# A change to a kernel

A Trainium2 kernel in raw Bass. Each change is traced through the code before it is run; then its result is given, and at the end why.

## The inputs

From the reference program:

~~~python
D_MODEL = 2048
BATCH = 1
SEQ = 256
DEPTH = 1
N_META = 16
RWKV_HEAD = 64
RWKV_HEADS = D_MODEL // RWKV_HEAD
RWKV_DIM = RWKV_HEADS * RWKV_HEAD
DECAY_LORA = 96
ICL_LORA = 96
GATE_LORA = 256
DECAY_SCALE = math.exp(-0.5)
GN_EPS = 64e-5
POOL_WINDOWS = (2, 4, 8, 16)
POOL_GROUPS = len(POOL_WINDOWS)
POOL_DIM = D_MODEL // 2
POOL_GROUP_DIM = POOL_DIM // POOL_GROUPS
N_BRANCHES = 2
RWKV_SPLITS = (RWKV_DIM, RWKV_DIM, RWKV_DIM, DECAY_LORA, ICL_LORA, GATE_LORA)
RWKV_COLS = sum(RWKV_SPLITS)
IN_COLS = RWKV_COLS + POOL_DIM + N_BRANCHES * D_MODEL
PEER_HEADS = 8
PEER_TOPK = 16
N_KEYS = 128
N_EXPERTS = N_KEYS * N_KEYS
PEER_KEY_DIM = 256
PEER_HALF = PEER_KEY_DIM // 2
PEER_BLOCK = 128
DN_ALPHA = (2.0 * DEPTH) ** 0.25
DN_BETA = (8.0 * DEPTH) ** -0.25
LN_EPS = 1e-5
kernel_name = 'hybrid_rwkv7_pool_peer_deepnorm'
_drawn_inputs = setup_inputs
def setup_inputs(seed: int = 0) -> dict:
    key = jax.random.key(seed)
    ks = iter(jax.random.split(key, 40))
    nrm = lambda shape, scale: jax.random.normal(next(ks), shape, jnp.float32) * scale
    uni = lambda shape, lo, hi: jax.random.uniform(next(ks), shape, jnp.float32, lo, hi)
    L, D = DEPTH, D_MODEL
    return {
        'x': nrm((BATCH, SEQ, D), 1.0),
        'meta_tokens': nrm((N_META, D), 1.0),
        'ln_in_g': 1.0 + nrm((D,), 0.05),
        'ln_in_b': nrm((D,), 0.05),
        'w_in': nrm((L, D, IN_COLS), D ** -0.5),
        'mu_shift': uni((L, RWKV_COLS), 0.0, 1.0),
        'w0': uni((L, RWKV_DIM), -4.0, 2.0),
        'w_w2': nrm((L, DECAY_LORA, RWKV_DIM), DECAY_LORA ** -0.5),
        'a0': nrm((L, RWKV_DIM), 0.5),
        'w_a2': nrm((L, ICL_LORA, RWKV_DIM), ICL_LORA ** -0.5),
        'w_g2': nrm((L, GATE_LORA, RWKV_DIM), GATE_LORA ** -0.5),
        'k_k': 0.85 + nrm((L, RWKV_DIM), 0.05),
        'k_a': 1.0 + nrm((L, RWKV_DIM), 0.05),
        'r_k': nrm((L, RWKV_HEADS, RWKV_HEAD), 0.1),
        'gn_g': 1.0 + nrm((L, RWKV_DIM), 0.05),
        'gn_b': nrm((L, RWKV_DIM), 0.05),
        'w_pool': nrm((L, POOL_GROUPS, POOL_GROUP_DIM, POOL_GROUP_DIM), POOL_GROUP_DIM ** -0.5),
        'pool_scale': 1.0 + nrm((L, POOL_DIM), 0.1),
        'b_gate': nrm((L, N_BRANCHES, D), 0.1),
        'w_branch_a': nrm((L, RWKV_DIM, D), RWKV_DIM ** -0.5),
        'w_branch_b': nrm((L, POOL_DIM, D), POOL_DIM ** -0.5),
        'w_out': nrm((L, D, D), DN_BETA * D ** -0.5),
        'ln1_g': 1.0 + nrm((L, D), 0.05),
        'ln1_b': nrm((L, D), 0.05),
        'w_q_peer': nrm((L, D, PEER_HEADS * PEER_KEY_DIM), D ** -0.5),
        'sub_keys': nrm((L, 2, N_KEYS, PEER_HALF), PEER_HALF ** -0.5),
        'u_table': nrm((L, N_EXPERTS, D), D ** -0.5),
        'v_table': nrm((L, N_EXPERTS, D), DN_BETA),
        'ln2_g': 1.0 + nrm((L, D), 0.05),
        'ln2_b': nrm((L, D), 0.05),
    }
def setup_inputs(seed=0):
    import zlib
    import numpy as np
    out = dict(_drawn_inputs(seed))
    spreads = {}
    factors = {}
    for name, (base, spread) in spreads.items():
        noise = np.random.default_rng([zlib.crc32(name.encode()), seed]).standard_normal(out[name].shape)
        drawn = base * np.exp(spread * noise) if base else spread * noise
        out[name] = __import__('jax').numpy.asarray(drawn.astype(out[name].dtype))
    for name, factor in factors.items():
        out[name] = (out[name] * factor).astype(out[name].dtype)
    return out
~~~

## The kernel

This version passes the check below. Parts that the changes do not touch are left out, as marked.

~~~python
import concourse.bass as bass
from concourse import mybir
from contextlib import ExitStack
import numpy as np
F32 = mybir.dt.float32
I32 = mybir.dt.int32
U32 = mybir.dt.uint32
F32R = mybir.dt.float32r
ALU = mybir.AluOpType
ACT = mybir.ActivationFunctionType
AX = mybir.AxisListType
P = 128
D = 2048
KT = D // P
META = 16
SEQ = 256
T = META + SEQ
TT = SEQ // P
HEAD = 64
PAIRS = D // P
CH = 64
NCH = 5
TP = NCH * CH
PAD = TP - T
DECAY_LORA = ICL_LORA = 96
GATE_LORA = 256
DECAY = float(np.exp(-0.5))
GN_EPS = 64e-5
LN_EPS = 1e-5
LORA0 = 3 * D
POOL0 = LORA0 + DECAY_LORA + ICL_LORA + GATE_LORA
# ... lines 32 to 41 left out
C_IOTA = C_LEV + 64 * (LEVELS - 1 + 1)
NCONST = C_IOTA + 16
# ... lines 44 to 61 left out
 V_OMR, V_OMK, V_OMV, V_W0H, V_A0H, V_KAH, V_KAC) = range(19)
NRAW, NVEC = 12, 19
class Core:
    def __init__(self, nc, ctx):
        self.nc, self.ctx, self.sems = nc, ctx, []
    def sem(self, name, kept=False):
        s = self.nc.alloc_semaphore(name)
        if not kept:
            self.sems.append(s)
        return s
# ... lines 72 to 75 left out
    def sb(self, name, shape, dt=F32, ctx=None, side="left"):
        return (ctx or self.ctx).enter_context(self.nc.sbuf_tensor(name, shape, dt, side=side))
    def ps(self, name, shape, ctx):
        return ctx.enter_context(self.nc.psum_tensor(name, shape, F32))
    def open_weights(self, w, ctx):
        half = [P, KT // 2, P]
        self.w_raw, self.w_high, self.w_rest = ([self.sb(f"{n}{i}", half, ctx=ctx) for i in range(3)] for n in ("w_half", "w_half_high", "w_half_rest"))
        self.s_raw = [self.sem(f"w_half{i}", kept=True) for i in range(3)]
        self.s_rounded, self.s_split, self.s_used = (self.sem(n, kept=True) for n in ("w_half_rounded", "w_half_split", "w_half_used"))
# ... lines 85 to 87 left out
        self.merge_at = len(self.halves)
# ... lines 89 to 91 left out
    def load_half(self, sp, g):
        src, h, c0 = self.halves[g]
        wait(sp, self.s_split, g - 2)
        sp.dma_start(self.w_raw[g % 3][:], src[:, h * KT // 2:(h + 1) * KT // 2, c0:c0 + P]).then_inc(self.s_raw[g % 3], 16)
    def round_half(self, act, g):
        wait(act, self.s_used, g - 2)
        act.wait_ge(self.s_raw[g % 3], 16 * (g // 3) + 16)
        self.nc.scalar.copy(self.w_high[g % 3][:].bitcast(F32R), self.w_raw[g % 3][:]).then_inc(self.s_rounded, 1)
    def rest_half(self, dve, g):
        dve.wait_ge(self.s_rounded, g + 1)
        rest_bits(self.nc.vector, self.w_rest[g % 3][:], self.w_raw[g % 3][:], self.w_high[g % 3][:]).then_inc(self.s_split, 1)
def wait(eng, sem, value):
    if not isinstance(value, int) or value > 0:
        eng.wait_ge(sem, value)
def leading_bits(nc, high, x):
    return nc.vector.tensor_copy(high.bitcast(F32R), x)
def rest_bits(eng, low, x, high):
    return eng.tensor_tensor(low.bitcast(F32R), x, high, ALU.subtract)
def split(nc, high, low, x):
    leading_bits(nc, high, x)
    nc.vector.drain()
    return rest_bits(nc.vector, low, x, high)
def product(nc, out, wts, x, start, stop):
    (wh, wl), (xh, xl) = wts, x
# ... lines 116 to 151 stand in the diff
            nc.gpsimd.memset(raw[:], 0.0).then_inc(s_zero, 1)
            nc.gpsimd.memset(k.mu_lora[:], 0.0).then_inc(s_zero, 1)
            pool.wait_ge(s_zero, 2)
            rows = [mu] + [w[n][0].rearrange("(r c) -> r c", c=P) for n in ("w0", "a0", "k_k", "k_a")]
            rows += [w["r_k"][0].rearrange("(r two) c -> r (two c)", two=2)]
            rows += [w[n][0].rearrange("(r c) -> r c", c=P) for n in ("gn_g", "gn_b")]
            rows += [w["b_gate"][0].rearrange("b (r c) -> (b r) c", c=P), w["pool_scale"][0].rearrange("(r c) -> r c", c=P)]
            at = 0
            for r in rows:
                done = 0
                while done < r.shape[0]:
# ... lines 163 to 279 stand in the diff
    ("r", 1), ("Z", 1), ("u", 1), ("lw", 0), ("sp", 3), ("f", 6), ("e", 0),
    ("s", 1), ("W", 1), ("r", 2), ("Z", 2), ("u", 2), ("la", 0), ("sp", 4), ("f", 6),
    ("s", 2), ("W", 2), ("r", 3), ("Z", 3), ("u", 3), ("lg", 0), ("sp", 5), ("f", 6),
    ("ex", 0), ("s", 3), ("W", 3), ("r", 4), ("Z", 4), ("u", 4), ("nm", 0), ("f", 6), ("e", 1),
    ("s", 4), ("W", 4), ("Z", 5), ("bo", 0), ("yc", 0), ("ahead", 0), ("f", 4),
# ... lines 285 to 290 left out
def rwkv_stage(k, w):
    nc = k.nc
    with ExitStack() as ctx:
        sb = lambda name, shape: k.sb(name, shape, ctx=ctx)
        two = lambda name, shape: [sb(f"{name}{i}", shape) for i in range(2)]
        three = lambda name, shape: [sb(f"{name}{i}", shape) for i in range(3)]
        HK = KT // 2
# ... lines 298 to 323 left out
        q = {n: k.sem(f"r_{n}") for n in names}
        n_zero = 9
        ones = k.const[:, C_ONES:C_ONES + P]
        turn = k.const[:, C_IST:C_IST + CH]
# ... lines 328 to 330 left out
        s_ps, y_ps = ch[1][:, 0:CH], ch[1][:, P:P + SEQ]
        def mask(c0, n):
            return k.const[:, c0:c0 + CH].rearrange("p (c t) -> p c t", c=1).to_broadcast((P, n, CH))
# ... lines 334 to 339 left out
        def chunks(i):
            return range(1 if (1 << i) >= META else 0, NCH)
# ... lines 342 to 345 left out
                    if name in units and 0 <= p < (PAIRS + 4 if name in STREAM else PAIRS):
                        units[name](i, p, p % 2)
        Wg = w["w_g2"][0].rearrange("(j p) c -> p j c", p=P)
        block = ctx.enter_context(nc.Block())
# ... lines 350 to 356 stand in the diff
                                 (wg2[:], Wg[:, :, b * P:(b + 1) * P])):
                    sp.dma_start(dst, src).then_inc(q["lora_w"], 16)
            for g in range(PAIRS * 6, k.merge_at + 3):
                k.load_half(sp, g)
        @block.gpsimd
        def _(pool):
            for t in (*r, *kx, *v, sg, am):
                nc.gpsimd.memset(t[:, 0:PAD], 0.0).then_inc(q["zero"], 1)
            nc.gpsimd.memset(eps[:], GN_EPS).then_inc(q["zero"], 1)
        @block.tensor
        def _(pe):
            at = [0]
            def f(n, b, par):
                for _ in range(n):
                    tile, kt = divmod(at[0], KT)
                    g, kh = divmod(at[0], HK)
                    if g == k.merge_at:
                        return
                    if kt == 0:
                        wait(pe, q["shifted"], tile - 1)
                    if kh == 0:
                        pe.wait_ge(k.s_split, g + 1)
# ... lines 379 to 383 left out
            def lw(_, p, par):
                wait(pe, q["lora_w"], p * 48 + 48)
                wait(pe, q["tok"], p * 2)
                wait(pe, q["bonr"], p)
                nc.tensor.matmul(low[:, 0:T], ww2[:], k.lora[0:DECAY_LORA, 0, :], start=True, stop=True).then_inc(q["lora_mm"], 1)
            def la(_, p, par):
                wait(pe, q["sig"], p * 3 + 1)
                nc.tensor.matmul(low[:, 0:T], wa2[:], k.lora[0:ICL_LORA, 1, :], start=True, stop=True).then_inc(q["lora_mm"], 1)
# ... lines 392 to 400 left out
            def bo(_, p, par):
                wait(pe, q["nroot"], p + 1)
                wait(pe, q["rk"], p + 1)
                nc.tensor.matmul(low[:, 0:SEQ], ones, rk[:, CH:TP], start=True, stop=True).then_inc(q["bonus"], 1)
# ... lines 405 to 488 left out
                wait(pe, q["sqr"], p + 1)
                nc.tensor.matmul(var_ps, ones, ysq[:], start=True, stop=True).then_inc(q["var"], 1)
            schedule({"f": f, "lw": lw, "la": la, "lg": lg, "nm": nm, "bo": bo, "gr": gr, "rb": rb, "rk": rk_, "t": t,
                      "Z": Z, "W": W_, "r": r_, "u": u_, "s": s_, "gm": gm, "gv": gv})
# ... lines 493 to 499 stand in the diff
                    return
                o = (V_OMR, V_OMK, V_OMV)[i]
                t = (r, kx, v)[i][par]
                if i == 0:
# ... lines 504 to 507 left out
                nc.scalar.activation(t[:, real], pr[(3 * p + i) % 2][:, 0:T], ACT.Copy, scale=cur[par][:, o:o + 1]).then_inc(q["own"], 1)
            def kn_(_, p, par):
                wait(act, q["shifted"], p * 3 + 3)
                wait(act, q["st"], p)
                nc.scalar.activation(kn[:], kx[par][:], ACT.Copy, scale=cur[par][:, V_KK:V_KK + 1])
                wait(act, q["norm"], p)
                nc.scalar.activation(sq[:], kx[par][:], ACT.Square, scale=cur[par][:, V_KK:V_KK + 1]).then_inc(q["ksq"], 1)
            def lw(_, p, par):
                wait(act, q["csum"], p)
                wait(act, q["lora_mm"], p * 3 + 1)
                nc.scalar.activation(sg[:, real], low[:, 0:T], ACT.Tanh, scale=0.5, bias=cur[par][:, V_W0H:V_W0H + 1]).then_inc(q["sig"], 1)
            def la(_, p, par):
                wait(act, q["st"], p)
                wait(act, q["lora_mm"], p * 3 + 2)
                nc.scalar.activation(am[:, real], low[:, 0:T], ACT.Tanh, scale=0.5, bias=cur[par][:, V_A0H:V_A0H + 1]).then_inc(q["sig"], 1)
            def lg(_, p, par):
                wait(act, q["done"], p - 2)
                wait(act, q["lora_mm"], p * 3 + 3)
                nc.scalar.copy(gate[p % 3][:], low[:, 0:SEQ]).then_inc(q["sig"], 1)
            def ex(_, p, par):
# ... lines 528 to 532 left out
                nc.scalar.activation(pm[:], csm[:], ACT.Exp, scale=-DECAY).then_inc(q["exps"], 1)
            def nm(_, p, par):
                wait(act, q["st"], p)
                wait(act, q["norm"], p + 1)
                nc.scalar.activation(rn[:], low[:, 0:TP], ACT.Sqrt).then_inc(q["nroot"], 1)
            def ab(_, p, par):
                wait(act, q["shifted"], p * 3 + 3)
                wait(act, q["tok"], p * 2)
                nc.scalar.copy(vst[:], c3(v[par][:])).then_inc(q["vst"], 1)
            def t(j, p, par):
                wait(act, q["tok_mm"], p * 2 + j + 1)
                n = min(8, 3 * NCH - 2 - 8 * j) * CH
                dst = tok[par][:].rearrange("p a b -> p (a b)")[:, 8 * j * CH:8 * j * CH + n]
                nc.scalar.copy(dst, low[:, 0:n]).then_inc(q["tok"], 1)
            def r_(c, p, par):
                wait(act, q["rhs"], p * 5 + c + 1)
                nc.scalar.copy(rhs[:], rhs_ps).then_inc(q["rhsc"], 1)
            def u_(c, p, par):
                wait(act, q["U"], p * 5 + c + 1)
                nc.scalar.copy(u[:], u_ps).then_inc(q["Uc"], 1)
            def y(_, p, par):
                wait(act, q["done"], p)
                wait(act, q["Yo"], p * 4 + 4)
                nc.scalar.copy(yc[:], y_ps).then_inc(q["Yc"], 1)
# ... lines 557 to 559 left out
            def gv(_, p, par):
                wait(act, q["done"], p)
                wait(act, q["var"], p + 1)
                nc.scalar.activation(rstd[:], var_ps, ACT.Sqrt, scale=1.0 / HEAD, bias=eps[:, 0:1]).then_inc(q["vsqrt"], 1)
            def ge(_, p, par):
                wait(act, q["y"], p + 1)
                nc.scalar.copy(k.ya_high[:, p, :].bitcast(F32R), yc[:]).then_inc(q["yhigh"], 1)
            wait(act, q["zero"], n_zero)
            schedule({"ahead": sp_, "sp": sp_, "e": e, "kn": kn_, "lw": lw, "la": la, "lg": lg, "ex": ex, "nm": nm, "ab": ab, "t": t, "r": r_, "u": u_,
                      "yc": y, "gm": gm, "gv": gv, "ge": ge})
        @block.vector
# ... lines 571 to 577 stand in the diff
                n.tensor_copy(cur[par][:], k.vec[:, :, p]).then_inc(q["rm"], 1)
            def e(i, p, par):
                tile = 3 * p + i
                if p >= PAIRS:
                    if tile < k.merge_at // 2:
                        dve.wait_ge(k.s_used, 2 * tile + 2)
                        n.tensor_copy(k.pool_in[:, tile - 3 * PAIRS, :], pr[tile % 2][:, 0:T]).then_inc(q["shifted"], 1)
                    return
                m = (V_MUR, V_MUK, V_MUV)[i]
                t = (r, kx, v)[i][par][:, PAD + 1:]
                wait(dve, q["own"], p * 3 + i + 1)
                n.scalar_tensor_tensor(out=t, in0=pr[tile % 2][:, 0:T - 1], scalar=cur[par][:, m:m + 1], in1=t,
                                       op0=ALU.mult, op1=ALU.add).then_inc(q["shifted"], 1)
            def la(_, p, par):
                wait(dve, q["sig"], p * 3 + 1)
                n.tensor_scalar(sg[:, real], sg[:, real], 0.5, 0.5, ALU.mult, ALU.add)
                d()
                n.tensor_tensor_scan(cs[:], k.const[:, C_SCAN:C_SCAN + TP], sg[:], 0.0, ALU.mult, ALU.add)
# ... lines 596 to 598 left out
                n.tensor_tensor(csm[:], cs[:], sg[:], ALU.subtract).then_inc(q["csum"], 1)
# ... lines 600 to 608 left out
            def bo(_, p, par):
                wait(dve, q["bonus"], p + 1)
                n.tensor_tensor(bon[p % 3][:], low[:, 0:SEQ], v[par][:, CH:TP], ALU.mult).then_inc(q["bonr"], 1)
# ... lines 612 to 641 left out
            def Z(i, p, par):
                wait(dve, q["Z"], p * 5 + i)
                c0 = chunks(i).start
                n.tensor_tensor(zs[:, c0:], c3(inv[0][:, c0 * CH:TP]), mask(C_LEV + CH * i, NCH - c0), ALU.mult).then_inc(q["Zst"], 1)
            def W_(i, p, par):
                c0 = chunks(i).start
                add = slice(c0 * CH, TP)
# ... lines 649 to 656 left out
            def s_(c, p, par):
                if c < NCH - 1:
# ... lines 659 to 661 left out
                    if c:
                        ins = n.scalar_tensor_tensor(out=new, in0=s_ps, scalar=end, in1=spc[:], op0=ALU.mult, op1=ALU.add)
                    else:
                        ins = n.tensor_scalar(new, s_ps, end, None, ALU.mult)
# ... lines 666 to 712 left out
def row_broadcast(v):
    return v.rearrange("(a d) -> a d", a=1).to_broadcast((P, D))
def merge_stage(k, w):
    nc = k.nc
    groups = len(POOL_WINDOWS)
    with ExitStack() as ctx:
        HK = KT // 2
# ... lines 720 to 722 left out
        ps = [[k.ps(f"merge_ps{i}{n}", [P, 512], ctx) for n in range(4)] for i in range(2)]
        wm, sums = k.pool_mix, k.pool_sums
        s_wm, s_pd, s_mix = k.sem("pool_wm"), k.sem("pool_d"), k.sem("pool_mixed")
# ... lines 726 to 728 left out
        block = ctx.enter_context(nc.Block())
# ... lines 730 to 732 left out
        def _(sp):
            for g in range(groups):
                sp.dma_start(wm[:, g, :, :], w["w_pool"][0, g].rearrange("(j p) d -> p j d", p=P)).then_inc(s_wm, 16)
            for g in range(first + 3, last):
                k.load_half(sp, g)
                if g == first + 12:
                    for i in range(2):
                        sp.dma_start(k.out_raw[i][:], w["w_out"][0].rearrange("(k p) c -> p k c", p=P)[:, 4 * i:4 * i + 4, 0:512]).then_inc(k.s_out_w[i], 16)
        @block.tensor
        def _(pe):
            def tile(m, n, xs):
                hs = [j for j, (o, _) in enumerate(parts) if o == n]
                for j in hs:
                    g = first + m * PARTS + j
                    pe.wait_ge(k.s_split, g + 1)
                    for kh in range(HK):
                        kt = parts[j][1] * HK + kh
# ... lines 750 to 752 left out
            def mix():
                pe.wait_ge(s_wm, 16 * groups)
                for g in range(groups):
                    pe.wait_ge(s_pd, g + 1)
                    for j in range(2):
                        for i in range(2):
                            mm = nc.tensor.matmul(mixed(2 * g + j), wm[:, g, i, j * P:(j + 1) * P], k.pool_in[:, 2 * g + i, META:T],
                                                  start=(i == 0), stop=(i == 1))
                        mm.then_inc(s_mix, 1)
# ... lines 762 to 775 left out
        def _(act):
            for m in range(KT):
                for j, (n, h) in enumerate(parts):
# ... lines 779 to 784 left out
                    if n < 2 and h == 1:
                        wait(act, s_done, m - 1)
                        act.wait_ge(k.s_used, g + 1)
                        nc.scalar.activation(gt[m % 2][:, n, :], ps[m % 2][n][:, 0:SEQ], ACT.Sigmoid,
                                             bias=k.vec[:, V_BG0 + n, m:m + 1]).then_inc(s_gate, 1)
                    if m == 0 and j == 3:
                        for y in range(2 * groups):
                            act.wait_ge(s_mix, y // 2 * 2 + 2)
                            nc.scalar.activation(k.ybT_high[:, y, :].bitcast(F32R), mixed(y), ACT.Copy,
                                                 scale=k.pool_scale[:, y:y + 1]).then_inc(s_yb_high, 1)
# ... lines 795 to 797 left out
        def _(dve):
            v = nc.vector
            def window(g):
                a = k.pool_in[:, 2 * g:2 * g + 2, :]
                x, size, c0, at = a, 1, 0, 0
                v.drain()
                while size < POOL_WINDOWS[g]:
# ... lines 805 to 807 left out
                    x, c0, size, at = y, c0 + size, 2 * size, 1 - at
# ... lines 809 to 838 left out
def out_stage(k, w):
    nc = k.nc
    NB = D // 512
    with ExitStack() as ctx:
        QK = KT // 4
        raw = k.out_raw
        wh, wt = ([k.sb(f"out_w{n}{i}", [P, QK, 512], ctx=ctx) for i in range(2)] for n in ("_high", "_rest"))
        gam, bet = (k.sb(f"ln1_{n}", [P, D], ctx=ctx)[:, :] for n in ("gamma", "beta"))
        stats, mv, rs = k.sb("ln1_stats", [P, TT, 4, 6], ctx=ctx), k.sb("ln1_mv", [P, TT, 2], ctx=ctx), k.sb("ln1_rs", [P, TT, 4], ctx=ctx)
        ps = [[k.ps(f"out_ps{i}{t}", [P, 512], ctx) for t in range(TT)] for i in range(2)]
        tp = [k.ps(f"out_turn{i}", [P, 512], ctx) for i in range(4)]
        s_w, s_gb = k.s_out_w, k.sem("out_gb")
        s_split, s_quarter = k.sem("out_split"), k.sem("out_quarter")
        s_mm = [k.sem("out_mm0"), k.sem("out_mm1")]
        s_ev = [k.sem("out_ev0"), k.sem("out_ev1")]
        s_var, s_rt, s_h, s_tp, s_tc = k.sem("ln1_var"), k.sem("ln1_root"), k.sem("ln1_h"), k.sem("ln1_turn"), k.sem("ln1_turned")
        W = w["w_out"][0].rearrange("(k p) c -> p k c", p=P)
        ident = k.const[:, C_ID:C_ID + P]
        block = ctx.enter_context(nc.Block())
        @block.sync
        def _(sp):
            for n in range(NB):
                for q4 in range(4):
                    if n == 0 and q4 < 2:
                        continue
                    wait(sp, s_split, 4 * n + q4 - 1)
                    sp.dma_start(raw[q4 % 2][:], W[:, q4 * QK:(q4 + 1) * QK, n * 512:(n + 1) * 512]).then_inc(s_w[q4 % 2], 16)
            sp.dma_start(gam, row_broadcast(w["ln1_g"][0])).then_inc(s_gb, 16)
            sp.dma_start(bet, row_broadcast(w["ln1_b"][0])).then_inc(s_gb, 16)
            for i in range(2):
                sp.wait_ge(s_split, 4 * NB - 1 + i)
                sp.dma_start(k.query_raw[i], w["w_q_peer"][0].rearrange("(k p) c -> p k c", p=P)[:, :, i * P:(i + 1) * P]).then_inc(k.s_query_w[i], 16)
        @block.tensor
        def _(pe):
            def step(m, first=False):
                for i in range(2):
                    if not first:
                        wait(pe, s_ev[i], m * TT)
                    for q4 in range(4):
                        wait(pe, s_split, m * 8 + 4 * i + q4 + 1)
                        for t in range(TT):
                            for kh in range(QK):
                                kt = q4 * QK + kh
# ... lines 882 to 928 left out
        def _(act):
            for t in range(TT):
                act.wait_ge(s_var, t + 1)
                nc.scalar.activation(rs[:, t, 2:3], rs[:, t, 1:2], ACT.Sqrt).then_inc(s_rt, 1)
            for t in range(TT):
                for q4 in range(4):
                    act.wait_ge(s_tp, t * 4 + q4 + 1)
                    nc.scalar.copy(k.h1T[:, 4 * q4:4 * q4 + 4, t * P:(t + 1) * P], tp[q4][:].rearrange("p (j t) -> p j t", t=P)).then_inc(s_tc, 1)
def route_peer_stage(k, w, out):
    nc = k.nc
    NEG = -3.0e38
# ... lines 940 to 946 left out
    with ExitStack() as ctx:
        sb = lambda name, shape, dt=F32: k.sb(name, shape, dt, ctx=ctx)
        wt = [k.query_raw, [sb(f"query_w1{i}", [P, KT, P]) for i in range(2)]]
# ... lines 950 to 965 left out
        gam, bet = sb("ln2_gamma", [P, D]), sb("ln2_beta", [P, D])
        y = sb("ln2_y", [P, D])
        stats, mv, rs = sb("ln2_stats", [P, 4, 6]), sb("ln2_mv", [P, 2]), sb("ln2_rs", [P, 4])
# ... lines 969 to 979 left out
        s_aid, s_gb, s_var, s_root, s_norm, s_out = k.sem("peer_aid"), k.sem("peer_gb"), k.sem("peer_var"), k.sem("peer_root"), k.sem("peer_norm"), k.sem("peer_out")
        W = w["w_q_peer"][0].rearrange("(k p) c -> p k c", p=P)
        ident = k.const[:, C_ID:C_ID + P]
# ... lines 983 to 990 left out
        block = ctx.enter_context(nc.Block())
        @block.sync
        def _(sp):
            sp.dma_start(keys[:], w["sub_keys"][0].rearrange("s k c -> k s c")).then_inc(s_key_in, 16)
            for h in range(1, HEADS):
                for i in range(2):
                    if h > 1:
                        sp.wait_ge(s_qmm, 2 * (h - 2) + i + 1)
                    col = (2 * h + i) * P
                    sp.dma_start(wt[h % 2][i][:], W[:, :, col:col + P]).then_inc(s_wq[h % 2][i], 16)
            sp.dma_start(gam[:], row_broadcast(w["ln2_g"][0])).then_inc(s_gb, 16)
            sp.dma_start(bet[:], row_broadcast(w["ln2_b"][0])).then_inc(s_gb, 16)
            for t in range(TT):
                for n in range(4):
                    sp.wait_ge(s_norm, 4 * t + n + 1)
                    sp.dma_start(out[0, t * P:(t + 1) * P, n * 512:(n + 1) * 512], y[:, n * 512:(n + 1) * 512]).then_inc(s_out, 16)
            sp.wait_ge(s_out, 16 * 4 * TT)
        @block.gpsimd
        def _(pool):
            for u in range(UNITS + 1):
                for i in range(UNIT):
                    if u < UNITS:
                        n = UNIT * u + i
                        t, h, j = place(n)
                        if t == 0 and j == 0:
                            pool.wait_ge(s_idx, h + 1)
                        if n >= RU:
                            pool.wait_ge(s_dot, n - RU + 1)
                        pool.indirect_dma_start(ur[n % RU][:], None, w["u_table"][0],
                                                bass.IndirectOffsetOnAxis(ap=k.idx[:, t, h, j:j + 1], axis=0)).then_inc(s_u[n % RU], 16)
                    for b in range(len(due(u))):
                        n = UNIT * due(u).start + len(due(u)) * i + b
                        t, h, j = place(n)
                        if n >= RV:
                            pool.wait_ge(s_added, n - RV + 1)
                        pool.indirect_dma_start(vr[n % RV][:], None, w["v_table"][0],
                                                bass.IndirectOffsetOnAxis(ap=k.idx[:, t, h, j:j + 1], axis=0)).then_inc(s_v[n % RV], 16)
        @block.tensor
        def _(pe):
# ... lines 1030 to 1033 left out
            def query(h, part, parts):
                for m in range(2 * KT * part // parts, 2 * KT * (part + 1) // parts):
                    i, kt = divmod(m, KT)
# ... lines 1037 to 1083 left out
        def _(act):
# ... lines 1085 to 1101 left out
            def root(t):
                act.wait_ge(s_var, t + 1)
                nc.scalar.activation(rs[:, 2:3], rs[:, 1:2], ACT.Sqrt).then_inc(s_root, 1)
# ... lines 1105 to 1135 left out
        def _(dve):
            v, d = nc.vector, nc.vector.drain
            v.tensor_scalar(aid[:], ident, ALPHA, None, ALU.mult).then_inc(s_aid, 1)
            def best16(value, index, values, left, where):
# ... lines 1140 to 1142 left out
                for o in where:
                    v.max_index(index(o)[:, 0:8], value(o)[:, 0:8], values(o))
                    ins = v.match_replace(left(o), value(o)[:, 0:8], values(o), NEG)
# ... lines 1146 to 1203 left out
            def finish(t):
# ... lines 1205 to 1210 left out
                norm_stats(nc, y[:, :], P, stats, mv, rs).then_inc(s_var, 1)
                dve.wait_ge(s_root, t + 1)
                dve.wait_ge(s_gb, 32)
                scale, p = rs[:, 2:3], rs[:, 3:4]
# ... lines 1215 to 1220 left out
                for n in range(4):
# ... lines 1222 to 1226 left out
                    v.tensor_tensor(y[:, c], y[:, c], bet[:, c], ALU.add).then_inc(s_norm, 1)
# ... lines 1228 to 1244 left out
def program(nc, w, out):
    ctx = ExitStack()
    with ctx:
        k = Core(nc, ctx)
        k.lora_tiles = ((LORA0, DECAY_LORA), (LORA0 + DECAY_LORA, ICL_LORA),
                        (POOL0 - GATE_LORA, P), (POOL0 - P, P))
        k.const = k.sb("constants", [P, NCONST])
        k.h = k.sb("h", [P, TT, D])
        k.vec = k.sb("vectors", [P, NVEC, PAIRS])
        k.pool_scale = k.sb("pool_scale_t", [P, POOL_DIM // P])
        k.mu_lora = k.sb("mu_lora", [P, 4])
        k.om_lora = k.sb("one_minus_mu_lora", [P, 4])
        k.idx = k.sb("experts", [P, TT, HEADS, TOPK], I32)
        k.gates = k.sb("gates", [P, TT, HEADS, TOPK])
        with ExitStack() as front:
# ... lines 1260 to 1271 stand in the diff
            k.release_sems()
            k.ybT = k.sb("ybT", [P, KT // 2, SEQ], ctx=front)
            k.ybT_high = k.sb("ybT_high", [P, KT // 2, SEQ], ctx=front)
            k.out_raw = [k.sb(f"out_w{i}", [P, 4, 512], side="right") for i in range(2)]
            merged = ExitStack()
            with ExitStack() as pool:
                k.pool_mix = k.sb("pool_mix", [P, len(POOL_WINDOWS), 2, 2 * P], ctx=pool, side="right")
                k.pool_sums = [k.sb(f"pool_sums{i}", [P, 2, T], ctx=pool, side="right") for i in range(2)]
            k.mT = k.sb("mergedT", [P, KT, SEQ], ctx=merged, side="right")
            k.mT_high = k.sb("mergedT_high", [P, KT, SEQ], ctx=merged, side="right")
            k.s_out_w = [k.sem(f"out_w{i}") for i in range(2)]
            k.query_raw = [x[:].rearrange("p a (b c) -> p (a b) c", c=P) for x in k.out_raw]
            k.s_query_w = [k.sem(f"query_w{i}") for i in range(2)]
            merge_stage(k, w)
        k.h1T = k.sb("h1T", [P, KT, SEQ])
# ... lines 1287 to 1289 left out
_INS = ["x", "meta_tokens", "ln_in_g", "ln_in_b", "w_in", "mu_shift", "w0", "w_w2", "a0", "w_a2", "w_g2", "k_k", "k_a", "r_k",
# ... lines 1291 to 1305 left out
~~~

## The check

Each version is built for the chip and then run in the instruction-level simulator with its race detector on. The run must end, and the outputs must be finite and agree with the reference within bounds. A version can fail by a data race, a semaphore race, a deadlock, NaN or inf, wrong values, a read of memory that it has not written, or a refusal by the build. The simulator fills memory that was never written with NaN and refuses most reads of bytes that still belong to an earlier tile.

## Change 1, to the kernel above

~~~diff
--- before.py
+++ after.py
@@ -116,36 +116,48 @@
     for n, (a, b) in enumerate(((wh, xh), (wh, xl), (wl, xh))):
         mm = nc.tensor.matmul(out, a.bitcast(F32R), b.bitcast(F32R), start=start and n == 0, stop=stop and n == 2)
     return mm
-def input_stage(k, w):
+def front_stage(k, w):
     nc = k.nc
     with ExitStack() as ctx:
-        xm = k.sb("x_meta", [META, D], ctx=ctx)
-        gam = k.sb("ln_in_gamma", [P, D], ctx=ctx)
-        bet = k.sb("ln_in_beta", [P, D], ctx=ctx)
-        raw = k.sb("raw_vectors", [P, 2, P], ctx=ctx)
-        stats = k.sb("ln_stats", [P, 3, 4, 6], ctx=ctx)
-        mv = k.sb("ln_mean_var", [P, 3, 2], ctx=ctx)
-        rs = k.sb("ln_rstd", [P, 3, 2], ctx=ctx)
-        tp = [k.ps(f"turn{i}", [P, 512], ctx) for i in range(4)]
-        pv = k.ps("turn_vectors", [P, 256], ctx)
-        s_zero, s_rest = k.sem("in_zero"), k.sem("in_rest")
-        s_x0, s_const, s_x, s_raw = k.sem("in_x0"), k.sem("in_const"), k.sem("in_x"), k.sem("in_raw")
-        s_gb, s_var, s_rstd, s_h = k.sem("in_gamma_beta"), k.sem("in_var"), k.sem("in_rstd"), k.sem("in_h")
-        s_turn, s_out, s_pv = k.sem("in_turned"), k.sem("in_evacuated"), k.sem("in_vectors_turned")
+        sb = lambda name, shape: k.sb(name, shape, ctx=ctx)
+        lraw, lhigh, lrest = (sb(f"lora_weights{n}", [P, KT, POOL0 - LORA0]) for n in ("", "_high", "_rest"))
+        turned = [sb(f"x_turned{i}", [P, KT, P]) for i in range(TT)]
+        meta_turned = sb("meta_turned", [P, KT, META])
+        raw, gb_raw, gb = sb("raw_vectors", [P, 2, P]), sb("ln_in_rows", [2 * KT, P]), sb("ln_in_vectors", [P, 2 * KT])
+        stats, mv, rs = sb("ln_stats", [P, 3, 4, 6]), sb("ln_mean_var", [P, 3, 2]), sb("ln_rstd", [P, 3, 2])
+        xm = turned[1][0:META].rearrange("p k t -> p (k t)")
+        gam, bet = (t[:].rearrange("p k t -> p (k t)") for t in turned)
+        tp = [k.ps(f"turn{i}", [P, 512], ctx) for i in range(3)]
+        pv = k.ps("turn_vectors", [P, 512], ctx)
+        pp = [k.ps(f"lora_project{i}", [P, T], ctx) for i in range(4)]
+        s_meta, s_x = k.sem("in_meta"), [k.sem("in_x0"), k.sem("in_x1")]
+        s_id, s_gb_raw, s_gb_turn, s_gb = k.sem("in_identity"), k.sem("in_ln_rows"), k.sem("in_ln_turned"), k.sem("in_ln_vectors")
+        s_const, s_zero, s_raw, s_pv, s_om = (k.sem(f"in_{n}") for n in ("const", "zero", "raw", "vectors_turned", "one_minus_mu"))
+        s_var, s_rstd, s_h = k.sem("in_var"), k.sem("in_rstd"), k.sem("in_h")
+        s_turn, s_meta_ev, s_ev, s_hT = k.sem("in_turned"), k.sem("in_meta_evacuated"), k.sem("in_evacuated"), k.sem("in_hT")
+        s_w, s_wround, s_wsplit = [k.sem(f"lora_w{g}") for g in range(4)], k.sem("lora_rounded"), k.sem("lora_split")
+        s_mm, s_own, s_mix, s_wide = k.sem("lora_projected"), k.sem("lora_own"), k.sem("lora_mixed"), k.sem("in_gamma_beta")
         ident = k.const[:, C_ID:C_ID + P]
-        tiles = [(xm[:, :], META, 0), (k.h[:, 0, :], P, META), (k.h[:, 1, :], P, META + P)]
+        tiles = [(xm, META), (k.h[:, 0, :], P), (k.h[:, 1, :], P)]
+        ORDER4 = (2, 3, 0, 1)
+        QK = KT // 4
         block = ctx.enter_context(nc.Block())
         @block.sync
         def _(sp):
-            sp.dma_start(k.h[:, 0, :], w["x"][0, 0:P, :]).then_inc(s_x0, 16)
-            sp.dma_start(k.h[:, 1, :], w["x"][0, P:SEQ, :]).then_inc(s_x, 16)
-            sp.dma_start(xm[:], w["meta_tokens"]).then_inc(s_x, 16)
-            sp.dma_start(gam[:], w["ln_in_g"].rearrange("(a d) -> a d", a=1).to_broadcast((P, D))).then_inc(s_gb, 16)
-            sp.dma_start(bet[:], w["ln_in_b"].rearrange("(a d) -> a d", a=1).to_broadcast((P, D))).then_inc(s_gb, 16)
-            sp.dma_start(k.const[:], w["consts"]).then_inc(s_const, 16)
+            for t in range(TT):
+                sp.dma_start(k.h[:, t, :], w["x"][0, t * P:(t + 1) * P, :]).then_inc(s_x[t], 16)
             src = w["w_in"][0].rearrange("(k p) c -> p k c", p=P)
             for g in range(4):
-                sp.dma_start(k.lora_raw[:, 4 * g:4 * g + 4, :], src[:, 4 * g:4 * g + 4, LORA0:POOL0]).then_inc(k.s_lora_w[g], 16)
+                sp.dma_start(lraw[:, QK * g:QK * g + QK, :], src[:, QK * g:QK * g + QK, LORA0:POOL0]).then_inc(s_w[g], 16)
+            for g in range(3):
+                k.load_half(sp, g)
+            sp.dma_start(k.const[:, P:NCONST], w["consts"][:, P:NCONST]).then_inc(s_const, 16)
+            for n, (dst, g) in enumerate(((gam, "ln_in_g"), (bet, "ln_in_b"))):
+                sp.wait_ge(s_hT, 4 * n + 5)
+                sp.dma_start(dst, row_broadcast(w[g])).then_inc(s_wide, 16)
+            for g in range(3, 6):
+                k.load_half(sp, g)
+            sp.wait_ge(s_const, 16)
         @block.gpsimd
         def _(pool):
             mu = w["mu_shift"][0, 0:3 * D].rearrange("(r c) -> r c", c=P)
@@ -163,117 +175,174 @@
                     n = min(r.shape[0] - done, P - at % P)
                     pool.dma_start(raw[at % P:at % P + n, at // P, :], r[done:done + n, :]).then_inc(s_raw, 16)
                     done, at = done + n, at + n
-            k.n_raw = at
             for i, (c0, n) in enumerate(k.lora_tiles):
                 pool.dma_start(k.mu_lora[0:n, i:i + 1], w["mu_shift"][0, c0:c0 + n].rearrange("(n a) -> n a", a=1)).then_inc(s_raw, 16)
         n_dma = 10 + len(k.lora_tiles)
+        @block.tensor
+        def _(pe):
+            pe.wait_ge(s_id, 16)
+            pe.wait_ge(s_gb_raw, 32)
+            nc.tensor.transpose(pv[:, 256:256 + 2 * KT], gb_raw[:], ident[0:2 * KT, 0:2 * KT]).then_inc(s_gb_turn, 1)
+            pe.wait_ge(s_h, 1)
+            for kt in range(KT):
+                mm = nc.tensor.transpose(tp[0][:, kt * META:(kt + 1) * META], xm[:, kt * P:(kt + 1) * P], ident[0:META, 0:META])
+            mm.then_inc(s_turn, 1)
+            for n in range(4 * TT):
+                t, q = divmod(n, 4)
+                pe.wait_ge(s_h, t + 2)
+                if n == 2:
+                    pe.wait_ge(s_meta_ev, 1)
+                if n > 2:
+                    pe.wait_ge(s_ev, n - 2)
+                for j in range(4):
+                    mm = nc.tensor.transpose(tp[(n + 1) % 3][:, j * P:(j + 1) * P], k.h[:, t, (4 * q + j) * P:(4 * q + j + 1) * P], ident)
+                mm.then_inc(s_turn, 1)
+            pe.wait_ge(s_raw, 16 * n_dma)
+            pe.wait_ge(s_gb, 1)
+            nc.tensor.transpose(pv[:, 0:P], raw[:, 0, :], ident)
+            nc.tensor.transpose(pv[:, P:2 * P], raw[:, 1, :], ident).then_inc(s_pv, 1)
+            def project(i, g):
+                c0, n = k.lora_tiles[i]
+                for kt in range(QK * g, QK * g + QK):
+                    mm = product(nc, pp[i][0:n, :], [x[:, kt, c0 - LORA0:c0 - LORA0 + n] for x in (lhigh, lrest)],
+                                 (k.hT_high[:, kt, :], k.hT[:, kt, :]), kt == 0, kt == KT - 1)
+                return mm
+            pe.wait_ge(s_hT, 1 + 4 * TT)
+            pe.wait_ge(s_wsplit, 1)
+            for i in ORDER4:
+                project(i, 0)
+            for i in ORDER4:
+                for g in range(1, 4):
+                    if i == ORDER4[0]:
+                        pe.wait_ge(s_wsplit, g + 1)
+                    mm = project(i, g)
+                mm.then_inc(s_mm, 1)
+        @block.scalar
+        def _(act):
+            act.dma_start(xm, w["meta_tokens"]).then_inc(s_meta, 16)
+            act.dma_start(k.const[:, 0:P], w["consts"][:, 0:P]).then_inc(s_id, 16)
+            for n, g in enumerate(("ln_in_g", "ln_in_b")):
+                act.dma_start(gb_raw[n * KT:(n + 1) * KT, :], w[g].rearrange("(r c) -> r c", c=P)).then_inc(s_gb_raw, 16)
+            def root(i):
+                n = tiles[i][1]
+                act.wait_ge(s_var, i + 1)
+                nc.scalar.activation(rs[0:n, i, 1:2], rs[0:n, i, 0:1], ACT.Sqrt).then_inc(s_rstd, 1)
+            root(0)
+            act.wait_ge(s_gb_turn, 1)
+            nc.scalar.copy(gb[:], pv[:, 256:256 + 2 * KT]).then_inc(s_gb, 1)
+            root(1)
+            act.wait_ge(s_gb, 1)
+            for n in range(4 * TT):
+                t, q = divmod(n, 4)
+                if n == 2:
+                    root(2)
+                act.wait_ge(s_turn, n + 2)
+                for j in range(4):
+                    kt = 4 * q + j
+                    ins = nc.scalar.activation(turned[t][:, kt, :], tp[(n + 1) % 3][:, j * P:(j + 1) * P], ACT.Identity,
+                                               scale=gb[:, kt:kt + 1], bias=gb[:, KT + kt:KT + kt + 1])
+                ins.then_inc(s_ev, 1)
+            for g in range(4):
+                act.wait_ge(s_w[g], 16)
+                nc.scalar.copy(lhigh[:, QK * g:QK * g + QK, :].bitcast(F32R), lraw[:, QK * g:QK * g + QK, :]).then_inc(s_wround, 1)
+            for g in range(3):
+                k.round_half(act, g)
+            def own(n):
+                i = ORDER4[n]
+                c = k.lora_tiles[i][1]
+                act.wait_ge(s_mm, n + 1)
+                nc.scalar.activation(k.lora[0:c, i, :], pp[i][0:c, :], ACT.Copy, scale=k.om_lora[0:c, i:i + 1]).then_inc(s_own, 1)
+            def curve(n, f):
+                i = ORDER4[n]
+                c = k.lora_tiles[i][1]
+                act.wait_ge(s_mix, n + 1)
+                nc.scalar.activation(k.lora[0:c, i, :], k.lora[0:c, i, :], f)
+            act.wait_ge(s_om, 1)
+            own(0)
+            own(1)
+            curve(0, ACT.Sigmoid)
+            curve(1, ACT.Sigmoid)
+            own(2)
+            curve(2, ACT.Tanh)
+            own(3)
         @block.vector
         def _(dve):
-            def rest_of_tile(i):
-                _, n, t0 = (tiles[1:] + tiles[:1])[i]
-                for q in range(4):
-                    g = 4 * i + q + 1
-                    dve.wait_ge(s_out, g)
-                    rest_bits(nc.vector, k.hT[:, 4 * q:4 * q + 4, t0:t0 + n], tp[q][:, 0:4 * n].rearrange("p (k t) -> p k t", k=4),
-                              k.hT_high[:, 4 * q:4 * q + 4, t0:t0 + n]).then_inc(s_rest, 1)
-            for i, (x, n, _) in enumerate(tiles[1:] + tiles[:1]):
-                if i < 2:
-                    dve.wait_ge((s_x0, s_x)[i], (16, 32)[i])
+            v, d = nc.vector, nc.vector.drain
+            def measure(i):
+                x, n = tiles[i]
                 for j in range(4):
-                    nc.vector.bn_stats(stats[0:n, i, j, :], x[:, 512 * j:512 * (j + 1)])
-                nc.vector.drain()
-                nc.vector.bn_aggr(mv[0:n, i, :], stats[0:n, i, :, :])
-                nc.vector.drain()
-                nc.vector.tensor_scalar(rs[0:n, i, 0:1], mv[0:n, i, 1:2], LN_EPS, None, ALU.add)
-                nc.vector.drain()
-                nc.vector.reciprocal(rs[0:n, i, 0:1], rs[0:n, i, 0:1]).then_inc(s_var, 1)
-            dve.wait_ge(s_gb, 32)
-            for i, (x, n, _) in enumerate(tiles[1:] + tiles[:1]):
-                if i:
-                    rest_of_tile(i - 1)
+                    v.bn_stats(stats[0:n, i, j, :], x[:, 512 * j:512 * (j + 1)])
+                d()
+                v.bn_aggr(mv[0:n, i, :], stats[0:n, i, :, :])
+                d()
+                v.tensor_scalar(rs[0:n, i, 0:1], mv[0:n, i, 1:2], LN_EPS, None, ALU.add)
+                d()
+                v.reciprocal(rs[0:n, i, 0:1], rs[0:n, i, 0:1]).then_inc(s_var, 1)
+            def centre(i):
+                x, n = tiles[i]
                 dve.wait_ge(s_rstd, i + 1)
-                nc.vector.tensor_scalar(x, x, mv[0:n, i, 0:1], rs[0:n, i, 1:2], ALU.subtract, ALU.mult)
-                nc.vector.drain()
-                nc.vector.tensor_tensor(x, x, gam[0:n, :], ALU.mult)
-                nc.vector.drain()
-                nc.vector.tensor_tensor(x, x, bet[0:n, :], ALU.add).then_inc(s_h, 1)
-            rest_of_tile(2)
+                v.tensor_scalar(x, x, mv[0:n, i, 0:1], rs[0:n, i, 1:2], ALU.subtract, ALU.mult).then_inc(s_h, 1)
+            def rounded(n):
+                t, q = divmod(n, 4)
+                own, at = slice(4 * q, 4 * q + 4), slice(META + t * P, META + (t + 1) * P)
+                dve.wait_ge(s_ev, n + 1)
+                v.tensor_copy(k.hT_high[:, own, at].bitcast(F32R), turned[t][:, own, :])
+                d()
+                rest_bits(v, k.hT[:, own, at], turned[t][:, own, :], k.hT_high[:, own, at]).then_inc(s_hT, 1)
+            dve.wait_ge(s_meta, 16)
+            measure(0)
+            dve.wait_ge(s_x[0], 16)
+            measure(1)
+            centre(0)
+            centre(1)
+            dve.wait_ge(s_x[1], 16)
+            measure(2)
+            dve.wait_ge(s_gb, 1)
+            dve.wait_ge(s_turn, 1)
+            wide = lambda c: gb[:, c * KT:(c + 1) * KT].rearrange("p (k a) -> p k a", a=1).to_broadcast((P, KT, META))
+            v.tensor_tensor(meta_turned[:], tp[0][:, 0:KT * META].rearrange("p (k t) -> p k t", t=META), wide(0), ALU.mult).then_inc(s_meta_ev, 1)
+            d()
+            v.tensor_tensor(meta_turned[:], meta_turned[:], wide(1), ALU.add)
+            centre(2)
+            d()
+            v.tensor_copy(k.hT_high[:, :, 0:META].bitcast(F32R), meta_turned[:])
+            d()
+            rest_bits(v, k.hT[:, :, 0:META], meta_turned[:], k.hT_high[:, :, 0:META]).then_inc(s_hT, 1)
+            for n in range(4 * TT):
+                rounded(n)
+            for g in range(4):
+                dve.wait_ge(s_wround, g + 1)
+                rest_bits(v, lrest[:, QK * g:QK * g + QK, :], lraw[:, QK * g:QK * g + QK, :], lhigh[:, QK * g:QK * g + QK, :]).then_inc(s_wsplit, 1)
             dve.wait_ge(s_pv, 1)
-            nc.vector.tensor_copy(k.vec[:, 0:8, :], pv[:, 0:P].rearrange("p (v r) -> p v r", r=16))
-            nc.vector.tensor_copy(k.vec[:, 8:NRAW, :], pv[:, P:P + 64].rearrange("p (v r) -> p v r", r=16))
-            nc.vector.tensor_copy(k.pool_scale[:], pv[:, P + 64:P + 72])
-            nc.vector.drain()
-            nc.vector.tensor_scalar(k.vec[:, V_OMR:V_OMV + 1, :], k.vec[:, V_MUR:V_MUV + 1, :], -1.0, 1.0, ALU.mult, ALU.add)
-            nc.vector.tensor_scalar(k.vec[:, V_W0H:V_A0H + 1, :], k.vec[:, V_W0:V_A0 + 1, :], 0.5, None, ALU.mult)
-            nc.vector.tensor_scalar(k.vec[:, V_KAH, :], k.vec[:, V_KA, :], 0.5, None, ALU.mult)
-            nc.vector.tensor_scalar(k.vec[:, V_KAC, :], k.vec[:, V_KA, :], -0.5, 1.0, ALU.mult, ALU.add)
-            nc.vector.tensor_scalar(k.om_lora[:], k.mu_lora[:], -1.0, 1.0, ALU.mult, ALU.add)
-        @block.scalar
-        def _(act):
-            for i, (_, n, _) in enumerate(tiles[1:] + tiles[:1]):
-                act.wait_ge(s_var, i + 1)
-                nc.scalar.activation(rs[0:n, i, 1:2], rs[0:n, i, 0:1], ACT.Sqrt).then_inc(s_rstd, 1)
-            g = 0
-            for i, (_, n, t0) in enumerate(tiles[1:] + tiles[:1]):
-                for q in range(4):
-                    g += 1
-                    act.wait_ge(s_turn, g)
-                    nc.scalar.copy(k.hT_high[:, 4 * q:4 * q + 4, t0:t0 + n].bitcast(F32R),
-                                   tp[(g - 1) % 4][:, 0:4 * n].rearrange("p (k t) -> p k t", k=4)).then_inc(s_out, 1)
-        @block.tensor
-        def _(pe):
-            pe.wait_ge(s_const, 16)
-            pe.wait_ge(s_raw, 16 * n_dma)
-            nc.tensor.transpose(pv[:, 0:P], raw[:, 0, :], ident)
-            nc.tensor.transpose(pv[:, P:2 * P], raw[:, 1, :], ident).then_inc(s_pv, 1)
-            g = 0
-            for i, (x, n, _) in enumerate(tiles[1:] + tiles[:1]):
-                pe.wait_ge(s_h, i + 1)
-                for q in range(4):
-                    g += 1
-                    if g > 4:
-                        pe.wait_ge(s_rest, g - 4)
-                    for j in range(4):
-                        mm = nc.tensor.transpose(tp[(g - 1) % 4][:, j * n:(j + 1) * n],
-                                                 x[:, (4 * q + j) * P:(4 * q + j + 1) * P], ident[0:n, 0:n])
-                    mm.then_inc(s_turn, 1)
-def lora_stage(k, w):
-    nc = k.nc
-    with ExitStack() as ctx:
-        raw = k.lora_raw
-        wh, wt = (k.sb(f"lora_weights{n}", [P, KT, POOL0 - LORA0], ctx=ctx) for n in ("_high", "_rest"))
-        pp = [k.ps(f"lora_project{i}", [P, T], ctx) for i in range(len(k.lora_tiles))]
-        s_w, s_split = k.s_lora_w, k.sem("lora_split")
-        s_mm, s_own, s_mix = k.sem("lora_projected"), k.sem("lora_own"), k.sem("lora_mixed")
-        block = ctx.enter_context(nc.Block())
-        @block.tensor
-        def _(pe):
-            for g in range(4):
-                pe.wait_ge(s_split, g + 1)
-                for i, (c0, n) in enumerate(k.lora_tiles):
-                    for kt in range(4 * g, 4 * g + 4):
-                        mm = product(nc, pp[i][0:n, :], [x[:, kt, c0 - LORA0:c0 - LORA0 + n] for x in (wh, wt)],
-                                     (k.hT_high[:, kt, :], k.hT[:, kt, :]), kt == 0, kt == KT - 1)
-                    if g == 3:
-                        mm.then_inc(s_mm, 1)
-        @block.vector
-        def _(dve):
-            for g in range(4):
-                dve.wait_ge(s_w[g], 16)
-                split(nc, *(x[:, 4 * g:4 * g + 4, :] for x in (wh, wt, raw))).then_inc(s_split, 1)
-            for i, (_, n) in enumerate(k.lora_tiles):
-                dve.wait_ge(s_own, i + 1)
-                nc.vector.scalar_tensor_tensor(out=k.lora[0:n, i, 1:T], in0=pp[i][0:n, 0:T - 1], scalar=k.mu_lora[0:n, i:i + 1],
-                                               in1=k.lora[0:n, i, 1:T], op0=ALU.mult, op1=ALU.add).then_inc(s_mix, 1)
-        @block.scalar
-        def _(act):
-            for i, (_, n) in enumerate(k.lora_tiles):
-                act.wait_ge(s_mm, i + 1)
-                nc.scalar.activation(k.lora[0:n, i, :], pp[i][0:n, :], ACT.Copy, scale=k.om_lora[0:n, i:i + 1]).then_inc(s_own, 1)
-            for i, f in ((0, ACT.Tanh), (2, ACT.Sigmoid), (3, ACT.Sigmoid)):
-                act.wait_ge(s_mix, i + 1)
-                n = k.lora_tiles[i][1]
-                nc.scalar.activation(k.lora[0:n, i, :], k.lora[0:n, i, :], f)
+            v.tensor_copy(k.vec[:, 0:8, :], pv[:, 0:P].rearrange("p (v r) -> p v r", r=16))
+            v.tensor_copy(k.vec[:, 8:NRAW, :], pv[:, P:P + 64].rearrange("p (v r) -> p v r", r=16))
+            v.tensor_copy(k.pool_scale[:], pv[:, P + 64:P + 72])
+            v.tensor_scalar(k.om_lora[:], k.mu_lora[:], -1.0, 1.0, ALU.mult, ALU.add).then_inc(s_om, 1)
+            d()
+            v.tensor_scalar(k.vec[:, V_OMR:V_OMV + 1, :], k.vec[:, V_MUR:V_MUV + 1, :], -1.0, 1.0, ALU.mult, ALU.add)
+            v.tensor_scalar(k.vec[:, V_W0H:V_A0H + 1, :], k.vec[:, V_W0:V_A0 + 1, :], 0.5, None, ALU.mult)
+            v.tensor_scalar(k.vec[:, V_KAH, :], k.vec[:, V_KA, :], 0.5, None, ALU.mult)
+            v.tensor_scalar(k.vec[:, V_KAC, :], k.vec[:, V_KA, :], -0.5, 1.0, ALU.mult, ALU.add)
+            for g in range(3):
+                k.rest_half(dve, g)
+            def mix(n):
+                i = ORDER4[n]
+                c = k.lora_tiles[i][1]
+                dve.wait_ge(s_own, n + 1)
+                v.scalar_tensor_tensor(out=k.lora[0:c, i, 1:T], in0=pp[i][0:c, 0:T - 1], scalar=k.mu_lora[0:c, i:i + 1],
+                                       in1=k.lora[0:c, i, 1:T], op0=ALU.mult, op1=ALU.add).then_inc(s_mix, 1)
+            def residual(g, op, t):
+                v.tensor_tensor(k.h[:, t, :], k.h[:, t, :], g, op)
+            dve.wait_ge(s_wide, 32)
+            dve.wait_ge(s_turn, 1 + 4 * TT)
+            residual(gam, ALU.mult, 0)
+            mix(0)
+            residual(gam, ALU.mult, 1)
+            mix(1)
+            residual(bet, ALU.add, 0)
+            mix(2)
+            residual(bet, ALU.add, 1)
+            mix(3)
 ORDER = (
     ("sp", 1), ("cv", 0), ("gr", 0), ("r", 0), ("t", 0), ("sp", 2), ("f", 6),
     ("u", 0), ("rb", 0), ("s", 0), ("rk", 0), ("t", 1), ("kn", 0), ("f", 6),
@@ -350,7 +419,7 @@
         @block.sync
         def _(sp):
             for b in range(PAIRS):
-                for u in range(6):
+                for u in range(6 if b else 0):
                     k.load_half(sp, b * 6 + u)
                 wait(sp, q["lora_mm"], b * 3)
                 for dst, src in ((ww2[:], w["w_w2"][0][:, b * P:(b + 1) * P]), (wa2[:], w["w_a2"][0][:, b * P:(b + 1) * P]),
@@ -493,7 +562,7 @@
         @block.scalar
         def _(act):
             def sp_(u, b, par):
-                if b * 6 + u < k.merge_at + 3:
+                if 3 <= b * 6 + u < k.merge_at + 3:
                     k.round_half(act, b * 6 + u)
             def e(i, p, par):
                 if p >= PAIRS:
@@ -571,7 +640,7 @@
         def _(dve):
             d, n = nc.vector.drain, nc.vector
             def sp_(u, b, par):
-                if b * 6 + u < k.merge_at + 3:
+                if 3 <= b * 6 + u < k.merge_at + 3:
                     k.rest_half(dve, b * 6 + u)
             def cv(_, p, par):
                 d()
@@ -1260,12 +1329,8 @@
             k.hT = k.sb("hT", [P, KT, T], ctx=front)
             k.hT_high = k.sb("hT_high", [P, KT, T], ctx=front)
             k.lora = k.sb("lora", [P, 4, T], ctx=front)
-            with ExitStack() as early:
-                k.lora_raw = k.sb("lora_weights", [P, KT, POOL0 - LORA0], ctx=early)
-                k.s_lora_w = [k.sem(f"lora_w{g}") for g in range(4)]
-                input_stage(k, w)
-                lora_stage(k, w)
             k.open_weights(w, front)
+            front_stage(k, w)
             k.ya_high, k.ya_rest = (k.sb(f"yaT_{n}", [P, KT, SEQ], ctx=front) for n in ("high", "rest"))
             k.pool_in = k.sb("pool_in", [P, POOL_DIM // P, T], ctx=front)
             rwkv_stage(k, w)
~~~

### Trace

1. The hunks, in order.
 - `input_stage` and `lora_stage` become one `front_stage`. It holds three [P,16,448] lora weight buffers, `turned[0..1]` (also `xm`, `gam`, `bet`), `meta_turned`, `gb_raw`, `gb`, three `tp` banks, `pv` and four `pp` tensors, plus about 29 semaphores.
 - Sync now loads halves 0 to 5. PE, ACT and DVE are rewritten. `k.n_raw` goes.
 - In `rwkv_stage`, the loads of b=0 are dropped, and rounding and splitting start at half 3.
 - In `program`, `open_weights` moves ahead of `front_stage`.

2. Space. `hT` and `hT_high` take 34816 B, `lora` 4352, the nine half buffers 36864, `h` 16384 and `vec` 1216.
 - Stage: 3·28672 = 86016, `turned` 16384, `meta_turned` 1024, `raw` 1024, `gb_raw` 512, `gb` 128, the statistics 336, giving 105424.
 - Small persistent tensors take 2112. The sum is 201168 B, against about 212,800 usable, so about 11,600 B remain for `constants`.
 - `NCONST` rests on left-out lines. It would have to exceed about 2900 columns to fail, and the visible parts suggest far fewer.

3. PSUM. `tp` is three full banks and `pv` one. `pp` is 4 × 1088 B, and at one bank each the total is exactly eight. Do two engines meet in a bank? `own(0)` reads `pp[2]` after `s_mm` 1, while PE writes `pp[3]`. With a bank each these are separate. The allocator's padding is not printed; unpadded, `pp[1]` would cross a bank, both here and in `lora_stage`, which had the same four shapes.

4. `tp` slots. Meta fills `tp[0]`, columns 0:256.
 - n=0 uses `tp[1]` and n=1 uses `tp[2]`. n=2 uses `tp[0]` after `s_meta_ev` 1, which the DVE multiply that reads it posts.
 - n=3 uses `tp[1]` after `s_ev` 1, n=5 uses `tp[0]` after `s_ev` 3, and n=7 uses `tp[2]` after `s_ev` 5, the evacuation of n=4. Each wait names the last reader.

5. Cycle between engines? DVE `centre(1)` needs `s_rstd` 2. ACT reaches `root(1)` after `s_gb_turn`, which PE posts first from DMA data alone. DVE `centre(2)` needs `s_rstd` 3, and ACT calls `root(2)` at n=2 after evacuating n=0 and 1, which need only `s_h` 2. PE n=4 needs `s_h` 3, from `centre(2)`. No cycle.

6. Aliases. `xm` is partitions 0:16 of `turned[1]`. ACT first writes `turned[1]` at n=4, after `s_turn` 6, so the meta transposes are done, and they followed `centre(0)`. `gam` lands on `turned[0]` after `s_hT` 5 (meta plus `rounded(0..3)`), and `bet` on `turned[1]` after `s_hT` 9. Both last readers have finished.

7. Constants. ACT loads columns 0:P under `s_id`, and `ident` starts at `C_ID`, whose value is left out; the name `in_identity` fits `C_ID` = 0. The rest is awaited by `sp.wait_ge(s_const, 16)` before the block ends. `pv[:, 256:288]` is read by ACT, which posts `s_gb`, and PE waits for that before writing `pv[:, 0:P]`.

8. Vectors. `s_raw` reaches 16·14 before PE posts `s_pv`. DVE waits for `s_pv` before reading `mu_lora`. ACT waits `s_om` before `om_lora`. The derived vectors read `k.vec` behind `d()`.

9. Halves. Loads 0 to 2 wait for nothing. Load 3 waits `s_split` 1, load 5 waits `s_split` 3, all posted by `rest_half` here. Sync sends `gam` and `bet` before these waits, so `s_wide` 32 arrives. In `rwkv_stage`, half 3 waits `s_raw[0]` 32 and `s_used` 1, and load 6 waits `s_split` 4. Counts continue correctly, since these semaphores are kept.

10. Lora products. PE does group 0 of tiles 2, 3, 0, 1, then groups 1 to 3 of each. Every accumulation has its own `pp`, with start at kt=0 only. The curves are Sigmoid for tiles 2 and 3 and Tanh for tile 0, as before.

11. The DVE tail is the new read-modify-write of `k.h`. Against PE it is guarded: `s_turn` 9 covers all transposes. Next, DVE against itself. The order is gam·h0, mix(0), gam·h1, mix(1), bet+h0, mix(2), bet+h1, mix(3). Is the write of `residual(gam, ALU.mult, 0)` complete before `residual(bet, ALU.add, 0)` reads the same 2048 columns? There is no `d()` in this tail.

12. The waits in between are `s_own` 1 and `s_own` 2. ACT runs `own(0)`, `own(1)`, and only then `curve(0)` with `s_mix` 1. So `s_own` 2 depends on `s_mm` 2 and `s_om`, neither of which follows gam·h0. No semaphore carries its completion back to DVE.

13. The h1 pair differs. Before bet+h1, `mix(2)` waits `s_own` 3. `own(2)` follows `curve(1)`, which waited `s_mix` 2, posted by `mix(1)` after gam·h1. Queue order of DVE completions then covers h1, but only h1.

14. Does distance close the h0 pair? The Trainium skill's VectorE page says queue order alone does not make a same-engine read after write safe, though one intervening DVE op removed the measured staleness. On silicon, three large ops would likely hide it, and the values would be right. A detector that asks for a drain or semaphore is not satisfied by that. The same function puts `d()` after `centre(2)` although that op already stands between writer and reader, and ACT waits on its own `s_gb` although `root(1)` stands between.

15. Remaining DVE pairs: `rounded` has `d()` between copy and `rest_bits`, the meta path has one after each step, and `measure` has three. `gb` broadcast over 16 columns is an ordinary SBUF operand beside one PSUM operand, so it is legal.

16. Weighing. Slots, aliases, counts and values hold. The one open place is `k.h[:, 0, :]`, written by the gamma product and read and rewritten by the beta sum with nothing ordering completion. If the detector judges pipelined accesses on one engine, a data race is expected there. If it accepts intervening ops as order, the version should pass. Space is a smaller doubt.

Verdict before the run: it fails with a data race (chance of passing: 42 in 100).

### Result

The version failed with a data race.

~~~text
RaceCondition: Single-core race (core 0)
READ(h) without proper synchronization with prior op WRITE(h) which is DVE instruction #60, but this READ is only synchronized with DVE instructions through #52.
Prior Instruction I-553 : DVE TensorTensor wait:S[in_turned]>=9 out=[dt.float32@h_set:[[4096, 128], [1, 2048]]] in=[dt.float32@h_set:[[4096, 128], [1, 2048]], dt.float32@x_turned0_set:[[2048, 128], [1, 2048]]] op=AluOpType.mult 
Current Instruction I-559 : DVE TensorTensor out=[dt.float32@h_set:[[4096, 128], [1, 2048]]] in=[dt.float32@h_set:[[4096, 128], [1, 2048]], dt.float32@x_turned1_set:[[2048, 128], [1, 2048]]] op=AluOpType.add 
~~~

## Trying a fix

Steps 11 and 12 found it: #60 (I-553) is `residual(gam, ALU.mult, 0)`, and I-559 is `residual(bet, ALU.add, 0)`. Recounted without drains, #52 writes `om_lora` and posts `s_om`, which `s_own` 2 carries back. One `d()` before the beta sums supplies the missing completion.

~~~diff
--- before.py
+++ after.py
@@ -340,4 +340,5 @@
             residual(gam, ALU.mult, 1)
             mix(1)
+            d()
             residual(bet, ALU.add, 0)
             mix(2)
~~~

The drain follows both gamma products, so the sum on either half of `k.h` reads finished data; `mix(0)` and `mix(1)` are covered too. It waits on nothing but earlier DVE work, so it adds no cycle, count or buffer. The build and the run up to I-559 already held. What remains is a fault hidden in the handover to `rwkv_stage`, where halves 3 to 5 arrive already loaded; the printed counts agree, but much of that stage is left out. Chance of passing: 87 in 100.

The patched version passed the check.

The run confirms that one `d()` is enough for the build and the simulator, and that `rwkv_stage` hid no second fault; the patched version was not run on a chip. The patch cures the fault. The forecast's "arrive already loaded" is too strong: `front_stage` only issues halves 3 to 5, and `round_half` waits for `s_raw`.

## Why change 1 failed

The rule comes from the message and the patch that passed: a DVE read of bytes that an earlier DVE op wrote needs a drain, or a semaphore that covers that write; queue order does not count. Before the change, `input_stage` met it with `nc.vector.drain()` between the gamma product and the beta sum.

On a chip likely only the checker objects: the Trainium skill's VectorE page says queue order alone is unsafe, yet one intervening DVE op removed the measured staleness, and three stand here. Not run.

The trace in hindsight. The verdict was right. Steps 11 and 12 decided it. Step 13's exemption of the h1 pair holds in the code (`mix(2)` waits `s_own` 3, behind `s_mix` 2); the patched version does not test it, since its `d()` also stands after the gamma product of h1. The space total of 201168 B, the 29 semaphores and the `tp` rotation recount correctly. Steps 2, 3 and 7 rested on unseen things: `NCONST`, PSUM padding and `C_ID`. The patched version's pass settles these for the build and simulator. The result also settles step 14's doubt: intervening ops do not count as order for this checker.

To carry over. When VectorE work is moved or interleaved with other VectorE ops, check for each read of bytes that an earlier VectorE op wrote that a drain, or a semaphore chain that starts at that write or at a later VectorE op, stands between the two; follow each wait back to the last VectorE instruction it really covers.
